# A change to a kernel

A Trainium2 kernel in raw Bass. Each change is traced through the code before it is run; then its result is given, and at the end why.

## The inputs

From the reference program:

~~~python
D_MODEL = 1024
BATCH = 1
SEQ = 512
DEPTH = 1
N_HEADS_A = 8
HEAD_DIM = 64
WIDTH_A = N_HEADS_A * HEAD_DIM
IDX_HEADS = 8
IDX_DIM = 64
TOPK_MAX = 256
N_HEADS_B = 8
WIDTH_B = N_HEADS_B * HEAD_DIM
N_BUCKETS = 32
MAX_DISTANCE = 128
PEER_HEADS = 8
N_KEYS = 128
N_EXPERTS = N_KEYS * N_KEYS
PEER_QDIM = 256
PEER_HALF = PEER_QDIM // 2
PEER_TOPK = 16
Q_BLOCK = 128
TOK_CHUNK = 128
EPS = 1e-6
IN_SPLIT_SIZES = (WIDTH_A, WIDTH_A, WIDTH_A,
                  IDX_HEADS * IDX_DIM, IDX_DIM, IDX_HEADS,
                  WIDTH_B, WIDTH_B, WIDTH_B,
                  D_MODEL, D_MODEL)
IN_WIDTH = 3 * WIDTH_A + IDX_HEADS * IDX_DIM + IDX_DIM + IDX_HEADS + 3 * WIDTH_B + 2 * D_MODEL
CHUNK = 64
N_META = 16
D_MIX = D_MODEL
D_ATTN = D_MIX // 2
N_HEADS = D_ATTN // HEAD_DIM
D_POOL = D_MIX - D_ATTN
POOL_WINDOWS = (2, 4, 8, 16)
N_POOL_GROUPS = len(POOL_WINDOWS)
POOL_GROUP_DIM = D_POOL // N_POOL_GROUPS
D_IN = 3 * D_ATTN + N_HEADS + D_POOL
def setup_inputs(seed=0):
    out = dict(first_inputs(seed))
    for name, value in second_inputs(seed + 1).items():
        if name != "x":
            out[name + "_2"] = value
    return out
def setup_inputs(seed=0):
    import zlib
    import numpy as np
    out = dict(_drawn_inputs(seed))
    spreads = {}
    factors = {'b_ada': 5.187,
     'norm1_g': 4.415,
     'norm2_g': 3.623,
     'rel_bias': 3.854,
     'q_norm_w_2': 6.209,
     'k_norm_w_2': 8.0}
    for name, (base, spread) in spreads.items():
        noise = np.random.default_rng([zlib.crc32(name.encode()), seed]).standard_normal(out[name].shape)
        drawn = base * np.exp(spread * noise) if base else spread * noise
        out[name] = __import__('jax').numpy.asarray(drawn.astype(out[name].dtype))
    for name, factor in factors.items():
        out[name] = (out[name] * factor).astype(out[name].dtype)
    return out
~~~

## The kernel

This version passes the check below. Parts that the changes do not touch are left out, as marked.

~~~python
import concourse.bass as bass
from concourse import mybir
from contextlib import ExitStack, contextmanager
P = 128
D = 1024
KT = D // P
T = 512
TT = T // P
META = 16
L2 = META + T
NH, DH = 8, 64
HP = NH // 2
TOPK = 128
BUCKETS = 32
REL = T + P - 1
PH, NK, PK = 8, 128, 16
ADA = 6 * D // P
FF = 2816 // P
EPS = 1e-6
GATED, TAKEN = -1e30, -3e38
SLOTS = 4
G, GS = 2, 4
GROUPS = PK // G
BEST_AFTER = 2
IDX_SCALE = 64 ** -0.5 * 8 ** -0.5
B_ADA, G1, G2, GF, N1, N2, QN, PS, BF = 0, 48, 56, 64, 72, 80, 88, 90, 94
SMALL = 96
S_QK, S_KI, S_WI, S_V, S_GATE = 0, 20, 21, 22, 30
S_PROJ, S_OUT, S_WQ = 46, 54, 62
S_IN2, S_V2, S_FG, S_POOL, S_OUT2, S_UP, S_DOWN = 78, 90, 94, 95, 96, 104, 148
TILES = 172
SQ0, MS = [0, 8, 16, 24, 40], [0, 1, 2, 3, 12]
class Signal:
    CREDIT = 4
    def __init__(self, sem):
        self.sem = sem
    def ready(self, n):
        return n + 1 + self.CREDIT
    def free(self, n, depth):
        return n + 1 + self.CREDIT - depth
class Steps:
    def __init__(self, eng, sem):
        self.eng, self.sem, self.n, self.shift = eng, sem, 0, 0
    def __call__(self, instruction):
        instruction.then_inc(self.sem, 1)
        self.n += 1
    def wait(self):
        self.eng.wait_ge(self.sem, self.shift + self.n)
    @contextmanager
    def loop(self, count, per):
        with self.eng.Fori(0, count) as i:
            base, shift = self.n, self.shift
            self.shift = shift + i * per
            yield i
            assert self.n - base == per, (self.n - base, per)
        self.n, self.shift = base + per * count, shift
def program(nc, xT, metaT, cond, w_ada, small, onehot, rel_bias, w_stream, sub_keys, experts, outT):
    f32, u32 = mybir.dt.float32, mybir.dt.uint32
    ALU, ACT, AX = mybir.AluOpType, mybir.ActivationFunctionType, mybir.AxisListType.X
    rel_dram = nc.dram_tensor("rel_rows", (NH, REL + 1), f32, kind="Internal").ap()
    ctx = ExitStack()
    with ctx:
        def sb(name, shape, dtype=f32):
            return ctx.enter_context(nc.sbuf_tensor(name, shape, dtype))
        def sem(name):
            return ctx.enter_context(nc.semaphore(name))
        x = sb("x", [P, KT, L2])
        hn = sb("hn", [P, KT, L2])
        ring = sb("ring", [P, SLOTS, D])
        vec = sb("vec", [P, SMALL])
        mod = sb("mod", [P, ADA])
# ... lines 72 to 82 left out
        col = sb("col", [P, 16])
        rel_sb = sb("rel_sb", [BUCKETS, NH])
        ARENA = 36300
        arena = sb("arena", [P, ARENA])
        used = [0]
        def take(*shape):
            n = 1
            for s in shape:
                n *= s
            a = arena[:, used[0]:used[0] + n]
            used[0] += n
            assert used[0] <= ARENA, used[0]
            if len(shape) == 2:
                a = a.rearrange("p (a b) -> p a b", b=shape[1])
            if len(shape) == 3:
                a = a.rearrange("p (a b c) -> p a b c", b=shape[1], c=shape[2])
            return a
        qk = take(20, T)
        QI, KA, QA, KB, QB = 0, 4, 8, 12, 16
# ... lines 102 to 104 left out
        gates = take(16, T)
# ... lines 106 to 111 left out
        logit = [take(T) for _ in range(2)]
# ... lines 113 to 175 left out
        psum = ctx.enter_context(nc.psum_tensor("psum", [P, 8 * 512], f32))
        def bank(b, width=512, start=0):
            return psum[:, b * 512 + start:b * 512 + start + width]
        def seam(b, width=L2):
            return psum[:, (b + 1) * 512 - META:(b + 1) * 512 - META + width]
# ... lines 181 to 187 left out
        ada_ready = [sem(f"ada_ready{i}") for i in range(SLOTS)]
# ... lines 189 to 192 left out
        def signal(engine, name):
            s = Signal(sem(name))
            signals[engine].append(s)
            return s
        tile_done = signal("pe", "tile_done")
# ... lines 198 to 205 left out
        dense_dve = signal("dve", "dense_dve")
        dense_act = signal("act", "dense_act")
        rel_done = signal("pe", "rel_done")
        rel_copied = signal("dve", "rel_copied")
        idx_done = signal("pe", "idx_done")
        relu_done = signal("act", "relu_done")
# ... lines 212 to 229 left out
        a_done = signal("act", "a_done")
        yb_done = signal("pe", "yb_done")
        yb_taken = signal("dve", "yb_taken")
        key_done = signal("pe", "key_done")
        key_taken = signal("act", "key_taken")
        htok_done = signal("pe", "htok_done")
        htok_taken = signal("act", "htok_taken")
# ... lines 237 to 260 left out
        def start(eng, name):
            for s in signals[name]:
                eng.sem_inc(s.sem, Signal.CREDIT)
        def tell(eng, steps, s):
            steps.wait()
            eng.sem_inc(s.sem, 1)
        block = ctx.enter_context(nc.Block())
        @block.sync
        def _(sp_eng):
            eng = sp_eng
            eng.dma_start(x[:, :, META:], xT.rearrange("(k p) t -> p k t", p=P)).then_inc(x_loaded, 16)
            eng.dma_start(vec[:], small).then_inc(vec_loaded, 16)
            for j in range(SLOTS):
                eng.dma_start(ring[:, j, :], w_stream[j]).then_inc(ring_ready[j], 16)
            eng.dma_start(x[:, :, 0:META], metaT.rearrange("(k p) t -> p k t", p=P))\
               .then_inc(meta_loaded, 16)
            with eng.Fori(0, TILES // SLOTS - 1) as q:
                for j in range(SLOTS):
                    eng.wait_ge(tile_done.sem, tile_done.ready(q * SLOTS + j))
                    eng.dma_start(ring[:, j, :], w_stream[(q + 1) * SLOTS + j]).then_inc(ring_ready[j], 16)
            for m in range(KT):
                eng.wait_ge(o_ready.sem, o_ready.ready(m))
                eng.dma_start(outT[m * P:(m + 1) * P, :], outb[:, m, :]).then_inc(out_stored, 16)
            eng.wait_ge(out_stored, 16 * KT)
        @block.tensor
        def _(pe):
            mm = nc.tensor.matmul
            start(pe, "pe")
            def tile(t0, j, q=0, per=0):
                n = t0 + j
                pe.wait_ge(ring_ready[n % SLOTS], 16 * (n // SLOTS + 1) + q * (16 * per // SLOTS))
                return ring[:, n % SLOTS, :].rearrange("p (k m) -> p k m", m=P)
            def norm(c, with_meta):
                for k in range(KT):
                    pe.wait_ge(sq_ready.sem, sq_ready.ready(SQ0[c] + k))
                    if k == 0 and c:
                        pe.wait_ge(ms_ready.sem, ms_ready.ready(MS[c] - 1))
                    if with_meta:
                        mm(seam(2, META), ones[:], sq[:, k % 2, 0:META], start=k == 0, stop=k == KT - 1)
                    mm(bank(3), ones[:], sq[:, k % 2, META:], start=k == 0, stop=k == KT - 1)\
                        .then_inc(sq_used.sem, 1)
            def dense(out, w, rhs):
                for k in range(w.shape[1]):
                    last = mm(out, w[:, k, :], rhs[:, k, :], start=k == 0, stop=k == w.shape[1] - 1)
                return last
# ... lines 306 to 314 left out
            with pe.Fori(0, 5) as q:
                for j in range(4):
                    w = tile(S_QK, j, q, 4)
                    pe.wait_ge(dense_dve.sem, dense_dve.free(q * 4 + j, 2))
                    dense(bank(j % 2), w, rhs).then_inc(tile_done.sem, 1)
            w = tile(S_KI, 0)
            pe.wait_ge(dense_dve.sem, dense_dve.free(20, 2))
            dense(bank(0), w, rhs).then_inc(tile_done.sem, 1)
            w = tile(S_WI, 0)
            pe.wait_ge(dense_dve.sem, dense_dve.free(21, 2))
            for i in range(TT):
                for k in range(KT):
                    last = mm(bank(1, NH, i * NH), hn[:, k, META + i * P:META + (i + 1) * P], w[:, k, 0:NH],
                              start=k == 0, stop=k == KT - 1)
            last.then_inc(tile_done.sem, 1)
            with pe.Fori(0, 2) as q:
                for j in range(4):
                    w = tile(S_V, j, q, 4)
                    pe.wait_ge(dense_dve.sem, dense_dve.free(22 + q * 4 + j, 2))
                    for i in range(TT):
                        for k in range(KT):
                            last = mm(bank(j % 2, P, i * P), hn[:, k, META + i * P:META + (i + 1) * P],
                                      w[:, k, :], start=k == 0, stop=k == KT - 1)
                    last.then_inc(tile_done.sem, 1)
            pe.wait_ge(dense_dve.sem, dense_dve.ready(29))
            with pe.Fori(0, 4) as q:
                for j in range(4):
                    w = tile(S_GATE, j, q, 4)
                    pe.wait_ge(dense_act.sem, dense_act.free(q * 4 + j, 2))
                    dense(bank(j % 2), w, rhs).then_inc(tile_done.sem, 1)
            n = 0
            for i in range(1, TT):
                for h in range(NH):
                    pe.wait_ge(relu_done.sem, relu_done.free(n, 2))
                    r = slice(64 * (h % 2), 64 * (h % 2) + 64)
                    mm(bank(4 + n % 2, P * (i + 1)), qk[r, QI + h // 2, i * P:(i + 1) * P],
                       ki[r, 0:P * (i + 1)], start=True, stop=True).then_inc(idx_done.sem, 1)
                    n += 1
            units = [(e, i) for e in range(2) for i in range(TT)]
            U = len(units)
            pe.wait_ge(relu_done.sem, relu_done.ready(23))
            with pe.Fori(0, HP) as q:
                pe.wait_ge(staged.sem, staged.ready(q))
                for u in range(U + 1):
# ... lines 359 to 361 left out
                        pe.wait_ge(s_taken.sem, s_taken.free(q * U + u, 2))
                        mm(bank(2 + u % 2, P * (i + 1)), stage[0][r, i * P:(i + 1) * P],
                           stage[1][r, 0:P * (i + 1)], start=True, stop=True).then_inc(s_done.sem, 1)
                    if u >= 1:
                        w = u - 1
                        e, i = units[w]
                        pe.wait_ge(p_done.sem, p_done.ready(q * U + w))
# ... lines 369 to 404 left out
                                  stage_v[:, i, 64 * e:64 * e + 64], az[i], start=i == 0, stop=i == TT - 1)
                    last.then_inc(yb_done.sem, 1)
            pe.wait_ge(yb_taken.sem, yb_taken.ready(HP - 1))
            pe.wait_ge(dense_act.sem, dense_act.ready(15))
            with pe.Fori(0, 2) as q:
                for j in range(4):
                    w = tile(S_PROJ, j, q, 4)
                    pe.wait_ge(dense_dve.sem, dense_dve.free(30 + q * 4 + j, 2))
                    dense(bank(2 * (j % 2)), w[:, 0:4, :], y[:, 0:4, :])
                    dense(bank(2 * (j % 2) + 1), w[:, 4:8, :], y[:, 4:8, :]).then_inc(tile_done.sem, 1)
            pe.wait_ge(dense_dve.sem, dense_dve.ready(37))
            with pe.Fori(0, 2) as q:
                for j in range(4):
                    w = tile(S_OUT, j, q, 4)
                    pe.wait_ge(dense_dve.sem, dense_dve.free(38 + q * 4 + j, 2))
                    dense(bank(j % 2), w, gates[:, 0:KT, :]).then_inc(tile_done.sem, 1)
            norm(1, False)
            pe.wait_ge(hn_ready.sem, hn_ready.ready(1))
# ... lines 423 to 429 left out
            with pe.Fori(0, 4) as q:
                for j in range(4):
                    w = tile(S_WQ, j, q, 4)
                    pe.wait_ge(dense_act.sem, dense_act.free(16 + q * 4 + j, 2))
                    dense(bank(j % 2), w, rhs).then_inc(tile_done.sem, 1)
                    pe.wait_ge(dense_act.sem, dense_act.ready(16 + q * 4 + j))
                    pe.wait_ge(key_taken.sem, key_taken.free(q * 4 + j, 2))
                    for i in range(TT):
                        last = mm(bank(2 + j % 2, P, i * P), qh[j % 2][:, i * P:(i + 1) * P],
                                  keys[:, q * 4 + j, :], start=True, stop=True)
                    last.then_inc(key_done.sem, 1)
            def v_rows(n, g, first, last_one):
                s = g % GS
                pe.wait_ge(diag_done.sem, diag_done.ready(n + g))
                for c in range(G):
                    for a in range(2):
                        last = mm(bank(2 + a), diag[:, s, c * P:(c + 1) * P], rows[:, s, c, D + a * 512:D + (a + 1) * 512],
                                  start=first and c == 0, stop=last_one and c == G - 1)
                last.then_inc(rows_used.sem, 1)
# ... lines 449 to 466 left out
            with pe.Fori(0, 3) as q:
                for j in range(4):
                    w = tile(S_IN2, j, q, 4)
                    pe.wait_ge(dense_dve.sem, dense_dve.free(46 + q * 4 + j, 2))
                    dense(seam(4 + 2 * (j % 2), META), w, meta)
                    dense(bank(5 + 2 * (j % 2)), w, rhs).then_inc(tile_done.sem, 1)
            pe.wait_ge(dense_dve.sem, dense_dve.ready(57))
            for j in range(4):
                w = tile(S_V2, j)
                pe.wait_ge(dense_dve.sem, dense_dve.free(58 + j, 2))
                for k in range(KT):
                    mm(bank(4 + j % 2, P)[0:META, :], hn[:, k, 0:META], w[:, k, :], start=k == 0, stop=k == KT - 1)
                for i in range(TT):
# ... lines 480 to 540 left out
            for g in range(4):
                last = mm(bank(2 + g), w[:, g, :], pooled[:, g, :], start=True, stop=True)
            last.then_inc(tile_done.sem, 1)
            pe.wait_ge(dense_dve.sem, dense_dve.ready(62))
            with pe.Fori(0, 2) as q:
                for j in range(4):
                    w = tile(S_OUT2, j, q, 4)
                    pe.wait_ge(dense_dve.sem, dense_dve.free(63 + q * 4 + j, 2))
                    dense(bank(j % 2), w, mix).then_inc(tile_done.sem, 1)
            norm(4, False)
            pe.wait_ge(hn_ready.sem, hn_ready.ready(4))
            with pe.Fori(0, FF // 2) as q:
                for j in range(4):
                    w = tile(S_UP, j, q, 4)
                    if j % 2 == 0:
                        pe.wait_ge(dense_dve.sem, dense_dve.free(71 + q * 2 + j // 2, 2))
                    dense(bank(j), w, rhs).then_inc(tile_done.sem, 1)
            pe.wait_ge(dense_dve.sem, dense_dve.ready(71 + FF - 1))
            with pe.Fori(0, 2) as q:
                for m in range(4):
                    pe.wait_ge(o_ready.sem, o_ready.free(q * 4 + m, 2))
# ... lines 562 to 568 left out
        def _(act):
            op = nc.scalar.activation
            start(act, "act")
            steps = Steps(act, own["act"])
            def hold():
                act.sem_inc(held["act"], 1)
            act.dma_start(cvec[:], cond.to_broadcast([P, D])).then_inc(cond_loaded, 16)
# ... lines 576 to 579 left out
            def norm(c, first):
                for k in range(KT):
                    act.wait_ge(sq_used.sem, sq_used.free(SQ0[c] + k, 2))
                    op(sq[:, k % 2, first:], x[:, k, first:], ACT.Square).then_inc(sq_ready.sem, 1)
                act.wait_ge(ms_ready.sem, ms_ready.ready(MS[c]))
                op(rstd[:, first:], rstd[:, first:], ACT.Sqrt).then_inc(root_ready.sem, 1)
            act.wait_ge(x_loaded, 16)
            norm(0, META)
            with act.Fori(0, 4) as q:
                for j in range(4):
                    act.wait_ge(tile_done.sem, tile_done.ready(S_GATE + q * 4 + j))
                    hold()
                    op(gates[:, q * 4 + j, :], bank(j % 2), ACT.Sigmoid).then_inc(dense_act.sem, 1)
            act.wait_ge(rel_stored, 16)
            n = 0
            for i in range(1, TT):
# ... lines 596 to 598 left out
                    op(relu[n % 2][:, 0:P * (i + 1)], bank(4 + n % 2, P * (i + 1)), ACT.Relu)\
                        .then_inc(relu_done.sem, 1)
                    n += 1
            units = [(e, i) for e in range(2) for i in range(TT)]
            U = len(units)
            def softmax_pair(base, lg, width, copy):
                for u in range(U + 1):
                    if u < U:
                        w = width(units[u][1])
                        act.wait_ge(s_taken.sem, s_taken.ready(base + u))
                        op(lg[u % 2][:, 0:w], lg[u % 2][:, 0:w], ACT.Exp, bias=col[:, 2 + u % 2:3 + u % 2],
                           accum_out=col[:, 4 + u % 2:5 + u % 2]).then_inc(exp_done.sem, 1)
                    if u >= 1:
                        act.wait_ge(t_done.sem, t_done.ready(base + u - 1))
                        act.wait_ge(pv_done.sem, pv_done.free(base + u - 1, 2))
                        copy(u - 1, units[u - 1][1])
            def copy_a(u, i):
                op(probT[u % 2][:, 0:i + 1, :], bank(4 + u % 2, P * (i + 1)).rearrange("p (a b) -> p a b", b=P),
                   ACT.Copy).then_inc(t_taken.sem, 1)
            with act.Fori(0, HP) as q:
                softmax_pair(q * U, logit, lambda i: P * (i + 1), copy_a)
            with steps.loop(HP, 16) as q:
                for e in range(2):
                    act.wait_ge(yb_done.sem, yb_done.free(q * 2 + e, 1))
# ... lines 623 to 632 left out
                    for n, i in enumerate(reversed(range(TT))):
                        act.wait_ge(u_done.sem, u_done.ready(item + n))
                        op(az[i], us_all[n][:, 0:T - i * P], ACT.Exp).then_inc(a_done.sem, 1)
            act.wait_ge(x_ready.sem, x_ready.ready(0))
            norm(1, META)
            for n in range(TT):
                act.wait_ge(htok_done.sem, htok_done.ready(n))
                op(h_tok[:, n, :], psum[:, (4 + 2 * (n % 2)) * 512:(6 + 2 * (n % 2)) * 512], ACT.Copy)\
                    .then_inc(htok_taken.sem, 1)
            with act.Fori(0, 4) as q:
                for j in range(4):
                    act.wait_ge(tile_done.sem, tile_done.ready(S_WQ + q * 4 + j))
                    act.wait_ge(key_done.sem, key_done.free(q * 4 + j, 2))
                    op(qh[j % 2][:], bank(j % 2), ACT.Copy).then_inc(dense_act.sem, 1)
                    act.wait_ge(key_done.sem, key_done.ready(q * 4 + j))
                    hold()
                    op(sc[:, :, q * 4 + j, :], bank(2 + j % 2).rearrange("p (a b) -> p a b", b=P), ACT.Copy)\
                        .then_inc(key_taken.sem, 1)
            def best_weights(n):
                act.wait_ge(best_done.sem, best_done.ready(n))
                op(best[:], best[:], ACT.Exp, bias=col[:, 8:9], accum_out=col[:, 9:10])\
                    .then_inc(best_exp.sem, 1)
            def diagonals(n, g):
                s = g % GS
                act.wait_ge(coef_done.sem, coef_done.ready(n + g))
                for c in range(G):
                    ins = op(diag[:, s, c * P:(c + 1) * P], ident[:], ACT.Copy, scale=coef[:, s, c:c + 1])
                    if c == G - 1:
                        steps.wait()
                        ins.then_inc(diag_done.sem, 1)
                    else:
                        steps(ins)
            def gelus(n, best_n=None):
                for g in range(GROUPS):
                    act.wait_ge(pre_done.sem, pre_done.ready(n + g))
                    op(pre[:, g % GS, :], pre[:, g % GS, :], ACT.Gelu).then_inc(gelu_done.sem, 1)
                    diagonals(n, g)
                    if g == BEST_AFTER and best_n is not None:
                        best_weights(best_n)
            def sum_out(j):
                act.wait_ge(rows_used.sem, rows_used.ready(j * (PH * GROUPS) + (PH * GROUPS - 1)))
                act.wait_ge(f_done.sem, f_done.free(j, 1))
                op(acc[:], psum[:, 2 * 512:4 * 512], ACT.Copy).then_inc(acc_done.sem, 1)
            with act.Fori(0, PH) as h:
                best_weights(h)
# ... lines 678 to 688 left out
            act.wait_ge(meta_loaded, 16)
            norm(3, 0)
            for n in range(8):
                act.wait_ge(dense_dve.sem, dense_dve.ready(46 + n))
                act.wait_ge(sq_used.sem, sq_used.free(4 * KT + n, 2))
                op(sq[:, n % 2, :], big[:, n, :], ACT.Square).then_inc(sq_ready.sem, 1)
                act.wait_ge(ms_ready.sem, ms_ready.ready(4 + n))
# ... lines 696 to 700 left out
            for h in range(NH):
                act.wait_ge(cumr_done.sem, cumr_done.ready(h))
                op(cum_row[:, h, :], seam(4), ACT.Copy, scale=-1.0).then_inc(cumr_taken.sem, 1)
            def copy_2(u, i):
                steps(op(probT2[u % 2][:, TT, :], bank(0, P, (u % 2) * P), ACT.Copy))
                steps(op(probT2[u % 2][:, 0:i + 1, :],
                         bank(6 + u % 2, P * (i + 1)).rearrange("p (a b) -> p a b", b=P), ACT.Copy))
                steps.wait()
                act.sem_inc(t_taken.sem, 1)
# ... lines 710 to 713 left out
            with act.Fori(0, FF // 2) as q:
                for j in range(2):
                    act.wait_ge(tile_done.sem, tile_done.ready(S_UP + q * 4 + 2 * j))
                    act.wait_ge(dense_dve.sem, dense_dve.free(71 + q * 2 + j, 2))
                    op(silu[j][:], bank(2 * j), ACT.Silu).then_inc(up_silu.sem, 1)
        @block.gpsimd
        def _(pool):
# ... lines 721 to 773 left out
            def gathers(n, h):
                for g in range(GROUPS):
                    s = g % GS
                    pool.wait_ge(rows_used.sem, rows_used.free(n + g, GS))
                    pool.sem_inc(held["pool"], 1)
                    steps(nc.gpsimd.tensor_copy(eslot[:, s, :], eidx[:, 0, bass.ds(h * PK + g * G, G)]))
                    steps.wait()
                    pool.sem_inc(held["pool"], 1)
                    for c in range(G):
                        nc.gpsimd.indirect_dma_start(
                            rows[:, s, c, :], None, experts,
                            bass.IndirectOffsetOnAxis(ap=eslot[:, s, c:c + 1], axis=0)).then_inc(rows_ready[s], 16)
            with steps.loop(TT, PH * GROUPS) as j:
                pool.wait_ge(idx_ready.sem, idx_ready.ready(j))
# ... lines 788 to 791 left out
        def _(dve):
            V = nc.vector
            start(dve, "dve")
            steps = Steps(dve, own["dve"])
            def hold():
                dve.sem_inc(held["dve"], 1)
            def sync():
                steps.wait()
                hold()
            def stt(out, a, s, b, op0, op1):
                return V.scalar_tensor_tensor(out=out, in0=a, scalar=s, in1=b, op0=op0, op1=op1)
            def ttr(out, a, b, op0, op1, accum):
                return V.tensor_tensor_reduce(out=out, in0=a, in1=b, scale=1.0,
                                              scalar=0.0 if op1 == ALU.add else TAKEN,
                                              op0=op0, op1=op1, accum_out=accum)
            def ada_tiles(q, js, n0):
                for j in js:
                    dve.wait_ge(ada_ready[j], 16 * (n0 // SLOTS + 1) + q * 16)
                    sync()
                    steps(ttr(junk_ada, ada[:, j, :],
                              cvec[:], ALU.mult, ALU.add, col[:, j:j + 1]))
                    steps.wait()
                    dve.sem_inc(ada_used.sem, 1)
            def ada_store(q, n0):
                sync()
                steps(V.tensor_tensor(mod[:, bass.ds(q * SLOTS + n0, SLOTS)], col[:, 0:SLOTS],
                                      vec[:, bass.ds(q * SLOTS + (B_ADA + n0), SLOTS)], ALU.add))
            dve.wait_ge(rel_done.sem, rel_done.ready(0))
            steps(V.tensor_copy(rel_row, bank(4, REL)[0:NH, :]))
            tell(dve, steps, rel_copied)
# ... lines 822 to 828 left out
            steps.wait()
            def norm(c, first, gain, shift=None, dst=hn):
                dve.wait_ge(sq_used.sem, sq_used.ready(SQ0[c] + KT - 1))
                sums = seam(2) if first == 0 else bank(3)
                steps(V.tensor_scalar(rstd[:, first:], sums, 1.0 / D, EPS, ALU.mult, ALU.add))
                tell(dve, steps, ms_ready)
                dve.wait_ge(root_ready.sem, root_ready.ready(MS[c]))
                steps(V.reciprocal(rstd[:, first:], rstd[:, first:]))
                steps.wait()
                for k in range(KT):
                    steps(stt(dst[:, k, first:], x[:, k, first:], gain[:, k:k + 1], rstd[:, first:],
                              ALU.mult, ALU.mult))
                if shift is not None:
                    steps.wait()
                    for k in range(KT):
                        steps(V.tensor_scalar(dst[:, k, first:], dst[:, k, first:], shift[:, k:k + 1], None, ALU.add))
                tell(dve, steps, hn_ready)
            norm(0, META, gain1, mod[:, 0:KT])
            with steps.loop(5, 4 + SLOTS + 1) as q:
                for j in range(4):
                    dve.wait_ge(tile_done.sem, tile_done.ready(S_QK + q * 4 + j))
                    steps(V.tensor_scalar(qk[:, q * 4 + j, :], bank(j % 2), 1.0, None, ALU.mult))
                    tell(dve, steps, dense_dve)
                    ada_tiles(q, [j], 16)
                ada_store(q, 16)
            dve.wait_ge(tile_done.sem, tile_done.ready(S_KI))
            steps(V.tensor_copy(ki[:], bank(0)))
            tell(dve, steps, dense_dve)
            dve.wait_ge(tile_done.sem, tile_done.ready(S_WI))
            steps(V.tensor_copy(wi[:], bank(1, TT * NH).rearrange("p (a b) -> p a b", b=NH)))
            tell(dve, steps, dense_dve)
            with steps.loop(2, 4 + SLOTS + 1) as q:
                for j in range(4):
                    dve.wait_ge(tile_done.sem, tile_done.ready(S_V + q * 4 + j))
                    steps(V.tensor_scalar(v[:, :, bass.ds((q * 4 + j) * P, P)],
                                          bank(j % 2).rearrange("p (a b) -> p a b", b=P), 1.0, None, ALU.mult))
                    tell(dve, steps, dense_dve)
                    ada_tiles(q, [j], 36)
                ada_store(q, 36)
            ada_tiles(0, range(SLOTS), 44)
            ada_store(0, 44)
            steps(V.tensor_scalar(qk[:, QB:QB + 4, :], qk[:, QB:QB + 4, :], 0.125, None, ALU.mult))
            steps.wait()
            steps(stt(gain2[:], mod[:, 32:40], 1.0, vec[:, G2:G2 + KT], ALU.add, ALU.mult))
# ... lines 873 to 896 left out
            U = len(units)
            def finish_unit(base, u, lg, w):
                dve.wait_ge(exp_done.sem, exp_done.ready(base + u))
                steps(V.reciprocal(col[:, 6 + u % 2:7 + u % 2], col[:, 4 + u % 2:5 + u % 2]))
                steps.wait()
                steps(V.tensor_scalar(lg[u % 2][:, 0:w], lg[u % 2][:, 0:w], col[:, 6 + u % 2:7 + u % 2],
                                      None, ALU.mult))
                tell(dve, steps, p_done)
            dve.wait_ge(bias_loaded, 16)
            steps(V.tensor_copy(bias[:], y[:, :, ::-1]))
            with steps.loop(HP, 3 + 5 * U + 1) as q:
                dve.wait_ge(s_done.sem, s_done.free(q * U, 1))
# ... lines 909 to 954 left out
            with steps.loop(2, 4 * 3) as q:
                for j in range(4):
                    m = q * 4 + j
                    b = 2 * (j % 2)
                    dve.wait_ge(tile_done.sem, tile_done.ready(S_PROJ + m))
                    steps(V.tensor_tensor(gates[:, m, :], gates[:, m, :], bank(b), ALU.mult))
                    steps(V.tensor_tensor(gates[:, m + 8, :], gates[:, m + 8, :], bank(b + 1), ALU.mult))
                    steps.wait()
# ... lines 963 to 973 left out
            def bc(a, dims, axis):
                return a.unsqueeze(axis).to_broadcast(dims)
# ... lines 976 to 1034 left out
            CHOOSE = 1 + 2 + 4 + 2 + 3 + 2 + 3 + 1 + 1 + 2 + 1 + 6 + 1 + 1 + 1
            junks = [hn[:].rearrange("p a b -> p (a b)")[:, c * D:(c + 1) * D] for c in range(G)]
            def dots(n, slot_count, g):
                s = g % GS
                dve.wait_ge(rows_ready[s], slot_count)
                sync()
                for c in range(G):
                    steps(ttr(junks[c], rows[:, s, c, 0:D], h_cur[:], ALU.mult, ALU.add, pre[:, s, c:c + 1]))
                tell(dve, steps, pre_done)
            def weights(n, h, g):
                s = g % GS
                dve.wait_ge(gelu_done.sem, gelu_done.ready(n))
                hold()
                steps(V.tensor_tensor(coef[:, s, :], pre[:, s, :], wgt[:, 0, bass.ds(h * PK + g * G, G)], ALU.mult))
                tell(dve, steps, coef_done)
            GROUP = G + 1
            def experts_of_head(j, h, also_next):
                base = j * (PH * GROUPS) + h * GROUPS
                parts = choose(j + 1, h, j * PH + h + PH) if also_next else iter(())
                for g in range(GROUPS):
                    dots(base + g, j * (PH * GROUPS // GS * 16 * G) + h * (GROUPS // GS * 16 * G)
                         + (g // GS + 1) * 16 * G, g)
                    weights(base + g, h, g)
                    next(parts, None)
            def begin_tile(j):
                sync()
                steps(V.tensor_copy(eidx[:, 0, :], eidx[:, 1, :]))
                steps(V.tensor_copy(wgt[:, 0, :], wgt[:, 1, :]))
                steps(V.tensor_copy(h_cur[:], h_tok[:, j, :]))
                tell(dve, steps, idx_ready)
            def tile_of_tokens(j, also_next):
                with steps.loop(PH, GROUPS * GROUP + (CHOOSE if also_next else 0)) as h:
                    experts_of_head(j, h, also_next)
                if also_next:
                    begin_tile(j + 1)
                dve.wait_ge(f_done.sem, f_done.ready(j))
                hold()
                for k in range(KT):
                    xs = x[:, k, bass.ds(j * P + META, P)]
                    steps(stt(xs, bank(4, P, k * P), mod[:, 40 + k:41 + k], xs, ALU.mult, ALU.add))
# ... lines 1075 to 1190 left out
def tiles(w):
    k, m = w.shape
    return w.reshape(k // P, P, m // P, P).transpose(2, 1, 0, 3).reshape(m // P, P, k)
def columns(vector):
    return vector.reshape(-1, P).T
def kernel(**inputs):
# ... lines 1197 to 1207 left out
    gate, up = tiles(a["w_gate_2"][0]), tiles(a["w_up_2"][0])
# ... lines 1209 to 1214 left out
        tiles(pad(wi, P)), tiles(np.concatenate([va, vb, ga, gb], axis=1)), tiles(both),
# ... lines 1216 to 1225 left out
        np.zeros((P, 1), w_in.dtype)], axis=1)
# ... lines 1227 to 1240 left out
    args = [nc.dram_tensor(n, v.shape, mybir.dt.from_np(v.dtype), kind="ExternalInput").ap()
            for n, v in arrays.items()]
    out = nc.dram_tensor("outT", (D, T), mybir.dt.float32, kind="ExternalOutput").ap()
# ... lines 1244 to 1247 left out
~~~

## The check

Each version is built for the chip and then run in the instruction-level simulator with its race detector on. The run must end, and the outputs must be finite and agree with the reference within bounds. A version can fail by a data race, a semaphore race, a deadlock, NaN or inf, wrong values, a read of memory that it has not written, or a refusal by the build. The simulator fills memory that was never written with NaN and refuses most reads of bytes that still belong to an earlier tile.

## Change 1, to the kernel above

~~~diff
--- before.py
+++ after.py
@@ -29,6 +29,8 @@
 S_PROJ, S_OUT, S_WQ = 46, 54, 62
 S_IN2, S_V2, S_FG, S_POOL, S_OUT2, S_UP, S_DOWN = 78, 90, 94, 95, 96, 104, 148
 TILES = 172
+V_QK, V_KI, V_WI, V_PROJ, V_OUT, V_IN2, V_V2, V_POOL, V_OUT2, V_UP = 0, 20, 21, 22, 30, 38, 50, 54, 55, 63
+A_V, A_GATE, A_WQ = 0, 8, 24
 SQ0, MS = [0, 8, 16, 24, 40], [0, 1, 2, 3, 12]
 class Signal:
     CREDIT = 4
@@ -230,6 +232,7 @@
         a_done = signal("act", "a_done")
         yb_done = signal("pe", "yb_done")
         yb_taken = signal("dve", "yb_taken")
+        gates_done = signal("act", "gates_done")
         key_done = signal("pe", "key_done")
         key_taken = signal("act", "key_taken")
         htok_done = signal("pe", "htok_done")
@@ -318,30 +321,16 @@
                     pe.wait_ge(dense_dve.sem, dense_dve.free(q * 4 + j, 2))
                     dense(bank(j % 2), w, rhs).then_inc(tile_done.sem, 1)
             w = tile(S_KI, 0)
-            pe.wait_ge(dense_dve.sem, dense_dve.free(20, 2))
+            pe.wait_ge(dense_dve.sem, dense_dve.free(V_KI, 2))
             dense(bank(0), w, rhs).then_inc(tile_done.sem, 1)
             w = tile(S_WI, 0)
-            pe.wait_ge(dense_dve.sem, dense_dve.free(21, 2))
+            pe.wait_ge(dense_dve.sem, dense_dve.free(V_WI, 2))
             for i in range(TT):
                 for k in range(KT):
                     last = mm(bank(1, NH, i * NH), hn[:, k, META + i * P:META + (i + 1) * P], w[:, k, 0:NH],
                               start=k == 0, stop=k == KT - 1)
             last.then_inc(tile_done.sem, 1)
-            with pe.Fori(0, 2) as q:
-                for j in range(4):
-                    w = tile(S_V, j, q, 4)
-                    pe.wait_ge(dense_dve.sem, dense_dve.free(22 + q * 4 + j, 2))
-                    for i in range(TT):
-                        for k in range(KT):
-                            last = mm(bank(j % 2, P, i * P), hn[:, k, META + i * P:META + (i + 1) * P],
-                                      w[:, k, :], start=k == 0, stop=k == KT - 1)
-                    last.then_inc(tile_done.sem, 1)
-            pe.wait_ge(dense_dve.sem, dense_dve.ready(29))
-            with pe.Fori(0, 4) as q:
-                for j in range(4):
-                    w = tile(S_GATE, j, q, 4)
-                    pe.wait_ge(dense_act.sem, dense_act.free(q * 4 + j, 2))
-                    dense(bank(j % 2), w, rhs).then_inc(tile_done.sem, 1)
+            pe.wait_ge(dense_dve.sem, dense_dve.ready(V_KI))
             n = 0
             for i in range(1, TT):
                 for h in range(NH):
@@ -350,6 +339,16 @@
                     mm(bank(4 + n % 2, P * (i + 1)), qk[r, QI + h // 2, i * P:(i + 1) * P],
                        ki[r, 0:P * (i + 1)], start=True, stop=True).then_inc(idx_done.sem, 1)
                     n += 1
+            pe.wait_ge(dense_dve.sem, dense_dve.ready(V_WI))
+            with pe.Fori(0, 2) as q:
+                for j in range(4):
+                    w = tile(S_V, j, q, 4)
+                    pe.wait_ge(dense_act.sem, dense_act.free(A_V + q * 4 + j, 2))
+                    for i in range(TT):
+                        for k in range(KT):
+                            last = mm(bank(j % 2, P, i * P), hn[:, k, META + i * P:META + (i + 1) * P],
+                                      w[:, k, :], start=k == 0, stop=k == KT - 1)
+                    last.then_inc(tile_done.sem, 1)
             units = [(e, i) for e in range(2) for i in range(TT)]
             U = len(units)
             pe.wait_ge(relu_done.sem, relu_done.ready(23))
@@ -362,6 +361,10 @@
                         pe.wait_ge(s_taken.sem, s_taken.free(q * U + u, 2))
                         mm(bank(2 + u % 2, P * (i + 1)), stage[0][r, i * P:(i + 1) * P],
                            stage[1][r, 0:P * (i + 1)], start=True, stop=True).then_inc(s_done.sem, 1)
+                    if u % 2 == 1:
+                        w = tile(S_GATE, u // 2, q, 4)
+                        pe.wait_ge(dense_act.sem, dense_act.free(A_GATE + q * 4 + u // 2, 2))
+                        dense(bank(u // 2 % 2), w, rhs).then_inc(tile_done.sem, 1)
                     if u >= 1:
                         w = u - 1
                         e, i = units[w]
@@ -405,18 +408,18 @@
                                   stage_v[:, i, 64 * e:64 * e + 64], az[i], start=i == 0, stop=i == TT - 1)
                     last.then_inc(yb_done.sem, 1)
             pe.wait_ge(yb_taken.sem, yb_taken.ready(HP - 1))
-            pe.wait_ge(dense_act.sem, dense_act.ready(15))
+            pe.wait_ge(dense_act.sem, dense_act.ready(A_WQ - 1))
             with pe.Fori(0, 2) as q:
                 for j in range(4):
                     w = tile(S_PROJ, j, q, 4)
-                    pe.wait_ge(dense_dve.sem, dense_dve.free(30 + q * 4 + j, 2))
+                    pe.wait_ge(dense_dve.sem, dense_dve.free(V_PROJ + q * 4 + j, 2))
                     dense(bank(2 * (j % 2)), w[:, 0:4, :], y[:, 0:4, :])
                     dense(bank(2 * (j % 2) + 1), w[:, 4:8, :], y[:, 4:8, :]).then_inc(tile_done.sem, 1)
-            pe.wait_ge(dense_dve.sem, dense_dve.ready(37))
+            pe.wait_ge(dense_dve.sem, dense_dve.ready(V_OUT - 1))
             with pe.Fori(0, 2) as q:
                 for j in range(4):
                     w = tile(S_OUT, j, q, 4)
-                    pe.wait_ge(dense_dve.sem, dense_dve.free(38 + q * 4 + j, 2))
+                    pe.wait_ge(dense_dve.sem, dense_dve.free(V_OUT + q * 4 + j, 2))
                     dense(bank(j % 2), w, gates[:, 0:KT, :]).then_inc(tile_done.sem, 1)
             norm(1, False)
             pe.wait_ge(hn_ready.sem, hn_ready.ready(1))
@@ -430,9 +433,9 @@
             with pe.Fori(0, 4) as q:
                 for j in range(4):
                     w = tile(S_WQ, j, q, 4)
-                    pe.wait_ge(dense_act.sem, dense_act.free(16 + q * 4 + j, 2))
+                    pe.wait_ge(dense_act.sem, dense_act.free(A_WQ + q * 4 + j, 2))
                     dense(bank(j % 2), w, rhs).then_inc(tile_done.sem, 1)
-                    pe.wait_ge(dense_act.sem, dense_act.ready(16 + q * 4 + j))
+                    pe.wait_ge(dense_act.sem, dense_act.ready(A_WQ + q * 4 + j))
                     pe.wait_ge(key_taken.sem, key_taken.free(q * 4 + j, 2))
                     for i in range(TT):
                         last = mm(bank(2 + j % 2, P, i * P), qh[j % 2][:, i * P:(i + 1) * P],
@@ -467,13 +470,13 @@
             with pe.Fori(0, 3) as q:
                 for j in range(4):
                     w = tile(S_IN2, j, q, 4)
-                    pe.wait_ge(dense_dve.sem, dense_dve.free(46 + q * 4 + j, 2))
+                    pe.wait_ge(dense_dve.sem, dense_dve.free(V_IN2 + q * 4 + j, 2))
                     dense(seam(4 + 2 * (j % 2), META), w, meta)
                     dense(bank(5 + 2 * (j % 2)), w, rhs).then_inc(tile_done.sem, 1)
-            pe.wait_ge(dense_dve.sem, dense_dve.ready(57))
+            pe.wait_ge(dense_dve.sem, dense_dve.ready(V_V2 - 1))
             for j in range(4):
                 w = tile(S_V2, j)
-                pe.wait_ge(dense_dve.sem, dense_dve.free(58 + j, 2))
+                pe.wait_ge(dense_dve.sem, dense_dve.free(V_V2 + j, 2))
                 for k in range(KT):
                     mm(bank(4 + j % 2, P)[0:META, :], hn[:, k, 0:META], w[:, k, :], start=k == 0, stop=k == KT - 1)
                 for i in range(TT):
@@ -541,11 +544,11 @@
             for g in range(4):
                 last = mm(bank(2 + g), w[:, g, :], pooled[:, g, :], start=True, stop=True)
             last.then_inc(tile_done.sem, 1)
-            pe.wait_ge(dense_dve.sem, dense_dve.ready(62))
+            pe.wait_ge(dense_dve.sem, dense_dve.ready(V_POOL))
             with pe.Fori(0, 2) as q:
                 for j in range(4):
                     w = tile(S_OUT2, j, q, 4)
-                    pe.wait_ge(dense_dve.sem, dense_dve.free(63 + q * 4 + j, 2))
+                    pe.wait_ge(dense_dve.sem, dense_dve.free(V_OUT2 + q * 4 + j, 2))
                     dense(bank(j % 2), w, mix).then_inc(tile_done.sem, 1)
             norm(4, False)
             pe.wait_ge(hn_ready.sem, hn_ready.ready(4))
@@ -553,9 +556,9 @@
                 for j in range(4):
                     w = tile(S_UP, j, q, 4)
                     if j % 2 == 0:
-                        pe.wait_ge(dense_dve.sem, dense_dve.free(71 + q * 2 + j // 2, 2))
+                        pe.wait_ge(dense_dve.sem, dense_dve.free(V_UP + q * 2 + j // 2, 2))
                     dense(bank(j), w, rhs).then_inc(tile_done.sem, 1)
-            pe.wait_ge(dense_dve.sem, dense_dve.ready(71 + FF - 1))
+            pe.wait_ge(dense_dve.sem, dense_dve.ready(V_UP + FF - 1))
             with pe.Fori(0, 2) as q:
                 for m in range(4):
                     pe.wait_ge(o_ready.sem, o_ready.free(q * 4 + m, 2))
@@ -585,11 +588,6 @@
                 op(rstd[:, first:], rstd[:, first:], ACT.Sqrt).then_inc(root_ready.sem, 1)
             act.wait_ge(x_loaded, 16)
             norm(0, META)
-            with act.Fori(0, 4) as q:
-                for j in range(4):
-                    act.wait_ge(tile_done.sem, tile_done.ready(S_GATE + q * 4 + j))
-                    hold()
-                    op(gates[:, q * 4 + j, :], bank(j % 2), ACT.Sigmoid).then_inc(dense_act.sem, 1)
             act.wait_ge(rel_stored, 16)
             n = 0
             for i in range(1, TT):
@@ -599,15 +597,27 @@
                     op(relu[n % 2][:, 0:P * (i + 1)], bank(4 + n % 2, P * (i + 1)), ACT.Relu)\
                         .then_inc(relu_done.sem, 1)
                     n += 1
+            with act.Fori(0, 2) as q:
+                for j in range(4):
+                    act.wait_ge(tile_done.sem, tile_done.ready(S_V + q * 4 + j))
+                    hold()
+                    op(v[:, :, bass.ds((q * 4 + j) * P, P)], bank(j % 2).rearrange("p (a b) -> p a b", b=P),
+                       ACT.Copy).then_inc(dense_act.sem, 1)
             units = [(e, i) for e in range(2) for i in range(TT)]
             U = len(units)
-            def softmax_pair(base, lg, width, copy):
+            def gate(q, j):
+                act.wait_ge(tile_done.sem, tile_done.ready(S_GATE + q * 4 + j))
+                hold()
+                op(gates[:, q * 4 + j, :], bank(j % 2), ACT.Copy).then_inc(dense_act.sem, 1)
+            def softmax_pair(base, lg, width, copy, between=None):
                 for u in range(U + 1):
                     if u < U:
                         w = width(units[u][1])
                         act.wait_ge(s_taken.sem, s_taken.ready(base + u))
                         op(lg[u % 2][:, 0:w], lg[u % 2][:, 0:w], ACT.Exp, bias=col[:, 2 + u % 2:3 + u % 2],
                            accum_out=col[:, 4 + u % 2:5 + u % 2]).then_inc(exp_done.sem, 1)
+                    if between and u % 2 == 1:
+                        between(u // 2)
                     if u >= 1:
                         act.wait_ge(t_done.sem, t_done.ready(base + u - 1))
                         act.wait_ge(pv_done.sem, pv_done.free(base + u - 1, 2))
@@ -616,7 +626,7 @@
                 op(probT[u % 2][:, 0:i + 1, :], bank(4 + u % 2, P * (i + 1)).rearrange("p (a b) -> p a b", b=P),
                    ACT.Copy).then_inc(t_taken.sem, 1)
             with act.Fori(0, HP) as q:
-                softmax_pair(q * U, logit, lambda i: P * (i + 1), copy_a)
+                softmax_pair(q * U, logit, lambda i: P * (i + 1), copy_a, lambda j: gate(q, j))
             with steps.loop(HP, 16) as q:
                 for e in range(2):
                     act.wait_ge(yb_done.sem, yb_done.free(q * 2 + e, 1))
@@ -633,6 +643,8 @@
                     for n, i in enumerate(reversed(range(TT))):
                         act.wait_ge(u_done.sem, u_done.ready(item + n))
                         op(az[i], us_all[n][:, 0:T - i * P], ACT.Exp).then_inc(a_done.sem, 1)
+            for m in (0, 8, 4, 12):
+                op(gates[:, m:m + 4, :], gates[:, m:m + 4, :], ACT.Sigmoid).then_inc(gates_done.sem, 1)
             act.wait_ge(x_ready.sem, x_ready.ready(0))
             norm(1, META)
             for n in range(TT):
@@ -689,7 +701,7 @@
             act.wait_ge(meta_loaded, 16)
             norm(3, 0)
             for n in range(8):
-                act.wait_ge(dense_dve.sem, dense_dve.ready(46 + n))
+                act.wait_ge(dense_dve.sem, dense_dve.ready(V_IN2 + n))
                 act.wait_ge(sq_used.sem, sq_used.free(4 * KT + n, 2))
                 op(sq[:, n % 2, :], big[:, n, :], ACT.Square).then_inc(sq_ready.sem, 1)
                 act.wait_ge(ms_ready.sem, ms_ready.ready(4 + n))
@@ -714,7 +726,7 @@
             with act.Fori(0, FF // 2) as q:
                 for j in range(2):
                     act.wait_ge(tile_done.sem, tile_done.ready(S_UP + q * 4 + 2 * j))
-                    act.wait_ge(dense_dve.sem, dense_dve.free(71 + q * 2 + j, 2))
+                    act.wait_ge(dense_dve.sem, dense_dve.free(V_UP + q * 2 + j, 2))
                     op(silu[j][:], bank(2 * j), ACT.Silu).then_inc(up_silu.sem, 1)
         @block.gpsimd
         def _(pool):
@@ -804,18 +816,18 @@
                 return V.tensor_tensor_reduce(out=out, in0=a, in1=b, scale=1.0,
                                               scalar=0.0 if op1 == ALU.add else TAKEN,
                                               op0=op0, op1=op1, accum_out=accum)
-            def ada_tiles(q, js, n0):
+            def ada_tiles(q, js, n0, per=SLOTS):
                 for j in js:
-                    dve.wait_ge(ada_ready[j], 16 * (n0 // SLOTS + 1) + q * 16)
+                    dve.wait_ge(ada_ready[j], 16 * (n0 // SLOTS + 1) + q * (16 * per // SLOTS))
                     sync()
                     steps(ttr(junk_ada, ada[:, j, :],
                               cvec[:], ALU.mult, ALU.add, col[:, j:j + 1]))
                     steps.wait()
                     dve.sem_inc(ada_used.sem, 1)
-            def ada_store(q, n0):
-                sync()
-                steps(V.tensor_tensor(mod[:, bass.ds(q * SLOTS + n0, SLOTS)], col[:, 0:SLOTS],
-                                      vec[:, bass.ds(q * SLOTS + (B_ADA + n0), SLOTS)], ALU.add))
+            def ada_store(q, n0, per=SLOTS):
+                sync()
+                steps(V.tensor_tensor(mod[:, bass.ds(q * per + n0, SLOTS)], col[:, 0:SLOTS],
+                                      vec[:, bass.ds(q * per + (B_ADA + n0), SLOTS)], ALU.add))
             dve.wait_ge(rel_done.sem, rel_done.ready(0))
             steps(V.tensor_copy(rel_row, bank(4, REL)[0:NH, :]))
             tell(dve, steps, rel_copied)
@@ -844,29 +856,24 @@
                         steps(V.tensor_scalar(dst[:, k, first:], dst[:, k, first:], shift[:, k:k + 1], None, ALU.add))
                 tell(dve, steps, hn_ready)
             norm(0, META, gain1, mod[:, 0:KT])
-            with steps.loop(5, 4 + SLOTS + 1) as q:
-                for j in range(4):
-                    dve.wait_ge(tile_done.sem, tile_done.ready(S_QK + q * 4 + j))
-                    steps(V.tensor_scalar(qk[:, q * 4 + j, :], bank(j % 2), 1.0, None, ALU.mult))
-                    tell(dve, steps, dense_dve)
-                    ada_tiles(q, [j], 16)
-                ada_store(q, 16)
+            def qk_out(q, j):
+                dve.wait_ge(tile_done.sem, tile_done.ready(S_QK + q * 4 + j))
+                steps(V.tensor_scalar(qk[:, q * 4 + j, :], bank(j % 2), 1.0, None, ALU.mult))
+                tell(dve, steps, dense_dve)
+            with steps.loop(4, 4 + 2 * (SLOTS + 1)) as q:
+                for half_q in range(2):
+                    for j in range(2):
+                        qk_out(q, 2 * half_q + j)
+                        ada_tiles(q, [2 * j, 2 * j + 1], 16 + 4 * half_q, 8)
+                    ada_store(q, 16 + 4 * half_q, 8)
+            for j in range(4):
+                qk_out(4, j)
             dve.wait_ge(tile_done.sem, tile_done.ready(S_KI))
             steps(V.tensor_copy(ki[:], bank(0)))
             tell(dve, steps, dense_dve)
             dve.wait_ge(tile_done.sem, tile_done.ready(S_WI))
             steps(V.tensor_copy(wi[:], bank(1, TT * NH).rearrange("p (a b) -> p a b", b=NH)))
             tell(dve, steps, dense_dve)
-            with steps.loop(2, 4 + SLOTS + 1) as q:
-                for j in range(4):
-                    dve.wait_ge(tile_done.sem, tile_done.ready(S_V + q * 4 + j))
-                    steps(V.tensor_scalar(v[:, :, bass.ds((q * 4 + j) * P, P)],
-                                          bank(j % 2).rearrange("p (a b) -> p a b", b=P), 1.0, None, ALU.mult))
-                    tell(dve, steps, dense_dve)
-                    ada_tiles(q, [j], 36)
-                ada_store(q, 36)
-            ada_tiles(0, range(SLOTS), 44)
-            ada_store(0, 44)
             steps(V.tensor_scalar(qk[:, QB:QB + 4, :], qk[:, QB:QB + 4, :], 0.125, None, ALU.mult))
             steps.wait()
             steps(stt(gain2[:], mod[:, 32:40], 1.0, vec[:, G2:G2 + KT], ALU.add, ALU.mult))
@@ -902,6 +909,7 @@
                 steps(V.tensor_scalar(lg[u % 2][:, 0:w], lg[u % 2][:, 0:w], col[:, 6 + u % 2:7 + u % 2],
                                       None, ALU.mult))
                 tell(dve, steps, p_done)
+            dve.wait_ge(dense_act.sem, dense_act.ready(A_GATE - 1))
             dve.wait_ge(bias_loaded, 16)
             steps(V.tensor_copy(bias[:], y[:, :, ::-1]))
             with steps.loop(HP, 3 + 5 * U + 1) as q:
@@ -956,6 +964,7 @@
                 for j in range(4):
                     m = q * 4 + j
                     b = 2 * (j % 2)
+                    dve.wait_ge(gates_done.sem, gates_done.ready(q * 2 + 1))
                     dve.wait_ge(tile_done.sem, tile_done.ready(S_PROJ + m))
                     steps(V.tensor_tensor(gates[:, m, :], gates[:, m, :], bank(b), ALU.mult))
                     steps(V.tensor_tensor(gates[:, m + 8, :], gates[:, m + 8, :], bank(b + 1), ALU.mult))
~~~

### Trace

1. Hunks in order.
 - New constants V_* and A_* index `dense_dve` and `dense_act`.
 - New signal `gates_done` (act).
 - PE: KI and WI use the names. The V block moves behind the index loop and waits on `dense_act`. The gate block goes into attention A at odd `u`, banks 0 and 1. PROJ, OUT, WQ, IN2, V2, POOL, OUT2 and UP are renumbered.
 - ACT: the sigmoid gate loop is removed. V copies come after the relus, gate copies go inside `softmax_pair`, and four in-place sigmoids follow phase B. Two index renames.
 - DVE: `ada_tiles` and `ada_store` take `per`; the QK loop is 4 trips with 8 ada tiles each, plus a tail; the V loop and ada 36..47 are removed. A wait on `dense_act` comes before the bias, and one on `gates_done` in PROJ.

2. `dense_dve` numbering. Old increments: QK 20, KI, WI, V 8, PROJ 8, OUT 8, IN2 12, V2 4, POOL 1, OUT2 8, UP. Without V: QK 0–19, KI 20, WI 21, PROJ 22–29, OUT 30–37, IN2 38–49, V2 50–53, POOL 54, OUT2 55–62, UP from 63. The constants give 22, 30, 38, 50, 54, 55 and 63. `ready(V_OUT - 1)` is 29, the last PROJ; `ready(V_V2 - 1)` is 49, the last IN2. Each equals the old number less 8.

3. `dense_act` numbering. ACT increments 8 for V, 16 for gates, 16 for WQ: starts 0, 8, 24. PE `ready(A_WQ - 1)` is 23, the last gate copy. WQ `free(24 + ..., 2)` keeps bank parity.

4. Ring order. PE consumes 0–19, 20, 21, then V 22–29, then gates. `if u % 2 == 1` with u in 0..8 fires at 1, 3, 5, 7, so `u // 2` is 0..3; HP = 4 trips give 16 tiles, 30–45. Tile 30: slot 2, wait 16*8 = 128, plus 16 per q. Last: tile 33+12 = 45, slot 1, 16*9+48 = 192 = 16*(45//4+1). The stream order is unchanged, so the SP loop sees `tile_done` in the same order.

5. Does the early index loop read qk and ki before they are written? `pe.wait_ge(dense_dve.sem, dense_dve.ready(V_KI))` means ki and all QK tiles are stored, since each `tell` waits for its steps. Banks 4 and 5 held `bank(4, REL)`, read by DVE before norm 0, hence before that signal. The later 0.125 scaling touches QB only; the index reads QI. Closed.

6. Banks 0 and 1 at the V block. KI's bank 0 and WI's bank 1 are read by DVE; `ready(V_WI)` precedes V. V tile 0 waits 0+1+4-2 = 3, covered by the credit of 4; V tile 2 waits 5, one copy done, bank 0. Gate 0 waits free(8,2) = 11, seven copies, the seventh being V tile 6 in bank 0. Gate 1 waits 12, V tile 7, bank 1. The last, index 23, waits 26, i.e. copy 21 done, bank 1. Parity holds. Attention A's printed scores use banks 2 and 3 and its transposes 4 and 5; the PV lines are left out, so its bank is not printed.

7. Can PE, ACT and DVE block each other in attention A? PE at u=1: score 1, gate 0, then `p_done` of unit 0. ACT at u=1: exp 1 needs `s_taken` 1, which needs only score 1 and DVE; then gate 0 needs PE's gate tile, already issued ahead of the `p_done` wait; then copy 0. Gate k on PE waits for ACT copy k-2, which ACT issues four units earlier. At u=7, gate 3 needs copy 1 from ACT's u=3. At q=1, gate 4 needs copy 2 of the previous trip. No cycle. Before that, V copies follow 24 relus; PE issues all index matmuls ahead of V, and DVE's consumption of relus does not follow a wait on V in the printed lines.

8. Who orders v for its readers now that ACT writes it? DVE has `dve.wait_ge(dense_act.sem, dense_act.ready(A_GATE - 1))`, index 7, value 12: all eight V copies, ahead of the HP loop. The loop's leading 3 steps and `staged` are partly left out, so which engine stages v is not printed; DVE's count of 3 fits q, k and v.

9. hn is read longer: gate tiles use `rhs` through attention A. The printed next writer of hn is norm 1, after PROJ and OUT, which wait for all gate tiles. Some of the lines between are left out.

10. Ada trips. `per=8`: waits 16*(16//4+1)+32q = 80+32q, and 96+32q for n0 = 20. q=0: 80, 96; q=2: 144, 160; q=3: 176, 192 = 12 rounds of 16, i.e. 48 tiles. Each half takes slots 0,1 then 2,3. Stores go to 16+8q and 20+8q; last 44..47. Steps per trip: 4 + 2*(4+1) = 14, as the loop asserts. Does the next half overwrite col too early? `ada_tiles` begins with `sync()`, which waits for the store. `qk_out(4, j)` covers tiles 16–19. `gain2` reads mod 32:40 after a later `steps.wait()`. Closed.

11. Sigmoids: order m = 0, 8, 4, 12 gives `gates_done` 0..3. DVE q=0 waits index 1 (0:4 and 8:12), q=1 waits index 3 (4:8 and 12:16); m and m+8 are covered both times. DVE's write after ACT's in-place operation is ordered by the same wait.

12. Same-engine read: ACT sigmoid reads gates that ACT copies wrote, with no direct wait on `dense_act`. Is the last copy, index 23, ordered? It is issued at u=7, q=3; afterwards ACT issues copy_a(6) and copy_a(7), each incrementing `t_taken`; PE's PV waits on it, and DVE and PE work of phase B precedes ACT's `u_done` waits. The Trainium skill's PSUM page states ScalarE's queue is strict FIFO, so a signal from a later ACT instruction stands behind the copy, and many waits lie between. The detector's treatment of this is the residual point.

13. Legality: ACT reads PSUM fp32 and writes SBUF; `[P, 4, T]` is 2048 elements per partition; v and its bank view are both [P, 4, 128]. Copying raw gates and applying Sigmoid later gives the same value. `softmax_pair` for attention 2 keeps `between=None`.

14. Weighing: counts, parities and waits agree everywhere printed. The riskiest new access is the sigmoid's read of the last gate copies, ordered by FIFO issue and the `t_taken` to `u_done` chain; next is v, closed by `dense_act.ready(A_GATE - 1)`. Hidden bank use of PV and possible hidden writers of hn remain unproved. The forecast is that the version passes.

Verdict before the run: it passes the check (chance of passing: 77 in 100).

### Result

The version passed the check.

## Why change 1 passed

A near version failed with a data race:

~~~text
RaceCondition: Single-core race (core 0)
READ(arena) without proper synchronization with prior op WRITE(arena) which is DVE instruction #149, but this READ is only synchronized with DVE instructions through #148.
Prior Instruction I-3738 : DVE TensorCopy wait:S[tile_done]>=25 out=[dt.float32@arena_set+10240:[[36300, 128], [1, 512]]] in=[dt.float32@psum_set:[[4096, 128], [1, 512]]]  update:S[dve_step]++1
[cut]
~~~

From that version to this one:

~~~diff
--- before.py
+++ after.py
@@ -331,4 +331,5 @@
                               start=k == 0, stop=k == KT - 1)
             last.then_inc(tile_done.sem, 1)
+            pe.wait_ge(dense_dve.sem, dense_dve.ready(V_KI))
             n = 0
             for i in range(1, TT):
~~~

The riskiest move is the index loop. The old kernel ran it after the V and gate blocks, behind `pe.wait_ge(dense_dve.sem, dense_dve.ready(29))`, value 34, so `ki` had long been stored. With those blocks moved away, the loop follows the WI matmuls directly.

WI waits only on `dense_dve.free(V_WI, 2)`, which is 21+1+4-2 = 24: the twenty QK copies and no more. The copy of `ki` is increment 20 and gives 25. The near version lacked `pe.wait_ge(dense_dve.sem, dense_dve.ready(V_KI))`, which waits for 20+1+4 = 25.

Its message fits. The prior write waits `S[tile_done]>=25`, which is `ready(S_KI)`, reads PSUM at offset 0 (bank 0), and writes `arena_set+10240`, the element right after `qk`, 20*512. That is `V.tensor_copy(ki[:], bank(0))`, DVE #149; the reader was synchronized only through #148, likely the last QK copy. The reader is cut from the message; likely it is the index matmul on `ki[r, 0:P * (i + 1)]`.

The deciding rule comes from the code: `free(n, 2)` covers increments through n-2 only. That engines order only through semaphores is stated by the Trainium skill (the architecture page). The missing wait's effect on a chip: not run.

The trace in hindsight. The forecast was right. Step 5 decided it: it quotes the `ready(V_KI)` wait that the near version lacked and says that it covers both `ki` and all QK tiles. Step 14 ranked the sigmoid read and `v` as riskiest and did not name `ki`, the proven weak place. Steps 6, 7, 8 and 9 rest partly on left-out lines (the PV banks, the DVE attention loop, staging of `v`, possible writers of `hn`); "fits q, k and v" in step 8 is a guess. The pass settles those doubts for the simulator, and step 12's doubt about the detector. Whether FIFO order alone makes step 12's last gate copy visible on a chip stays open.

To carry over. When a block that held a wait is moved from between a producer and a reader, compute which increment the remaining waits reach: a depth-2 `free(n, 2)` that protects a PSUM bank does not cover increment n-1, the SBUF copy the next matmul reads.
